# A change to a kernel

A Trainium2 kernel in Tile. Each change is traced through the code before it is run; then its result is given, and at the end why.

## The inputs

From the reference program:

~~~python
D_MODEL = 1024
BATCH = 1
SEQ = 256
DEPTH = 2
PLE_DIM = 256
N_EVEN = (DEPTH + 1) // 2
N_ODD = DEPTH // 2
DA_HEADS = 4
DA_HEAD_DIM = 64
DA_V_DIM = 2 * DA_HEAD_DIM
DA_QK_WIDTH = DA_HEADS * 2 * DA_HEAD_DIM
DA_WIDTH = DA_HEADS * DA_V_DIM
HG_HEADS = 4
HG_KDIM = 128
HG_VDIM = 128
HG_KWIDTH = HG_HEADS * HG_KDIM
HG_WIDTH = HG_HEADS * HG_VDIM
HG_CHUNK = 64
DL_HEADS = 16
DL_HEAD_DIM = D_MODEL // DL_HEADS
DL_PAIRS = ((128, 1), (512, 4), (2048, 16))
FFN_DIM = 4 * D_MODEL
ROPE_THETA = 500000.0
ROT_DIM = 64 // 4
ALPHA = (2 * DEPTH) ** 0.25
BETA = (8 * DEPTH) ** -0.25
LN_EPS = 1e-5
Q_BLOCK = 128
GRID_W = 64
CTX_LEN = 256
HEAD_DIM = 64
GLA_HEADS = 4
NA_HEADS = 6
SWA_HEADS = 6
SWA_KV_HEADS = 2
GLA_W = GLA_HEADS * HEAD_DIM
NA_W = NA_HEADS * HEAD_DIM
SWA_W = SWA_HEADS * HEAD_DIM
SWA_KV_W = SWA_KV_HEADS * HEAD_DIM
MIX_WIDTH = GLA_W + NA_W + SWA_W
GLA_RANK = 16
GLA_TAU = 16.0
GLA_CHUNK = 64
NA_KH = 8
NA_KW = 16
NA_QW = 16
NA_CB = NA_KW + NA_QW
def setup_inputs(seed=0):
    out = dict(first_inputs(seed))
    for name, value in second_inputs(seed + 1).items():
        if name != "x":
            out[name + "_2"] = value
    return out
def setup_inputs(seed=0):
    import zlib
    import numpy as np
    out = dict(_drawn_inputs(seed))
    spreads = {}
    factors = {'da_lambda': 8.0,
     'da_subln_g': 8.0,
     'hg_lb_logits': 8.0,
     'hg_norm_g': 8.0,
     'ple_norm_g': 4.135,
     'norm_mix_2': 4.272,
     'norm_ffn_2': 3.006,
     'gla_wa2_f_2': 2.898,
     'gla_norm_2': 8.0,
     'na_rpb_2': 8.0,
     'swa_sink_2': 8.0}
    for name, (base, spread) in spreads.items():
        noise = np.random.default_rng([zlib.crc32(name.encode()), seed]).standard_normal(out[name].shape)
        drawn = base * np.exp(spread * noise) if base else spread * noise
        out[name] = jnp.asarray(drawn.astype(out[name].dtype))
    for name, factor in factors.items():
        out[name] = (out[name] * factor).astype(out[name].dtype)
    return out
~~~

## The kernel

This version passes the check below. Parts that the changes do not touch are left out, as marked.

~~~python
import math
from contextlib import ExitStack
import numpy as np
import concourse.bass as bass
import concourse.tile as tile
from concourse import mybir
from concourse._compat import with_exitstack
F32 = mybir.dt.float32
F32R = mybir.dt.float32r
U32 = mybir.dt.uint32
AF = mybir.ActivationFunctionType
ALU = mybir.AluOpType
AX = mybir.AxisListType
P = 128
# ... lines 15 to 71 left out
    same = (s // 64) == (t // 64)
# ... lines 73 to 99 left out
def body(ctx: ExitStack, tc: tile.TileContext, A: dict, out: bass.AP):
    nc = tc.nc
    sb = ctx.enter_context(tc.tile_pool(name="sb", bufs=1))
    psp = ctx.enter_context(tc.tile_pool(name="psp", bufs=1, space=bass.MemoryType.PSUM))
    cnt = [0]
    def T(shape, dt, tag, bufs=1):
        cnt[0] += 1
        return sb.tile(list(shape), dt, name=f"{tag}_{cnt[0]}", tag=tag, bufs=bufs)
    PB = {"acc": 4, "sc": 2, "sm": 1, "fil": 1}
    def PT(tag, shape=(P, 512)):
        cnt[0] += 1
        return psp.tile(list(shape), F32, name=f"{tag}_{cnt[0]}", tag=tag, bufs=PB[tag])
# ... lines 112 to 116 left out
    def t2(shape, dt=F32):
        return T(shape, dt, "t2", NT2)
# ... lines 119 to 122 left out
    mm = nc.tensor.matmul
    V = nc.vector
# ... lines 125 to 128 left out
    x = [T([P, D], F32, "x", NX) for _ in range(2)]
# ... lines 130 to 146 left out
    def params():
        prow = T([P, CST_W - P], F32, "cst")[0:112, 0:P]
        V.memset(cT, 0.0)
        for i, n in enumerate(PRM):
# ... lines 151 to 153 left out
        pt = PT("fil")
# ... lines 155 to 180 left out
    def run(program):
        ws = stream["w"] = WeightStream([u for units, _ in program for u in units])
        for units, fn in program:
            fn(*[ws.get() for _ in units])
    def do(fn, *args):
        return ((), lambda: fn(*args))
    def weave(a, b, ahead=False):
        out, j = [], 0
        for i, it in enumerate(a):
            if not ahead:
                out.append(it)
            while j < len(b) and (j + 1) * len(a) <= (i + 1) * len(b):
                out.append(b[j])
                j += 1
            if ahead:
                out.append(it)
        return out + b[j:]
    def side_by_side(groups, side):
        n = sum(len(items) for _, items in groups)
        out, i, j = [], 0, 0
        for fine, items in groups:
            for a, it in enumerate(items):
                out.append(it)
# ... lines 204 to 213 left out
    def proj(w, kdim, chunks, xs, evac, t_outer=(), tag="acc", first=0):
        new = tag if callable(tag) else lambda: PT(tag)
# ... lines 216 to 224 left out
        for ci, (c0, n) in enumerate(chunks):
            units = [(w, 2 * ((u + first) % nu), 2, c0, n) for u in range(nu)]
            if ci in t_outer:
                def whole(*wts, ci=ci, n=n):
                    for i, x in enumerate(xs()):
                        ps = new()[:, 0:n]
# ... lines 231 to 233 left out
                items.append((units, whole))
            else:
                held = []
                for u in range(nu):
                    def part(wt, ci=ci, n=n, u=u, held=held):
                        x = xs()
                        if u == 0:
                            held.extend(new()[:, 0:n] for _ in x)
# ... lines 242 to 246 left out
                    items.append(([units[u]], part))
        return items
    def projT(w, kdim, c0, nb, xs, evac, tag="acc"):
        new = tag if callable(tag) else lambda shape: PT(tag, shape)
        held = []
        def part(wt, u):
            (wh, wl), xT = wt, xs.box["T"].both
            if u == 0:
                held.extend(new((P, 2, 256)) for _ in range((nb + 1) // 2))
            for kk in range(2):
                k = 2 * u + kk
                mh, ml = [m[:, k, :] for m in xT]
                for b in range(nb):
                    o = held[b // 2][:, b % 2, :]
                    bs = slice(b * P, (b + 1) * P)
                    mm(o, wh[:, kk, bs], mh, start=(k == 0 and b % 2 == 0), stop=False, skip_group_check=True)
                    mm(o, wh[:, kk, bs], ml, start=False, stop=False, skip_group_check=True)
                    mm(o, wl[:, kk, bs], mh, start=False, stop=(k == kdim - 1), skip_group_check=True)
# ... lines 265 to 267 left out
    def q4(ps):
        return ps.rearrange("p (k n) -> p k n", k=4)
    class Rot:
        def __init__(self, *tags):
            self.tags, self.i = tags, 0
        def __call__(self, shape=(P, 512)):
            self.i += 1
            return PT(self.tags[(self.i - 1) % len(self.tags)], shape)
    trot = Rot("sc")
# ... lines 277 to 284 left out
    def to_xT(src, xT, t, ps_of, g=None, b=None):
        for hf in range(2):
            p3 = q4(ps_of())
# ... lines 288 to 293 left out
            else:
                y = t2([P, 4, P])
                for j in range(4):
# ... lines 297 to 299 left out
                    else:
                        V.tensor_scalar(y[:, j, :], p3[:, j, :], g[:, k:k + 1], b[:, k:k + 1], ALU.mult, ALU.add)
                S.copy(ho, y)
                V.tensor_tensor(lo, y, ho, ALU.subtract)
    def rsqrt_eps(ms, n, eps, tag="st"):
        v = T([P, n], F32, tag + "a", 4)
        V.tensor_scalar(v, ms, eps, None, ALU.add)
# ... lines 307 to 313 left out
    def layer_norm(t, st, l, n, xT):
# ... lines 315 to 319 left out
        for hf in range(2):
            cs = slice(hf * 512, (hf + 1) * 512)
            S.activation(x[t][:, cs], x[t][:, cs], AF.Identity, bias=sh, scale=r)
        to_xT(x[t], xT, t, trot, PR(n + "_g", l), PR(n + "_b", l))
        for hf in range(2):
            cs = slice(hf * 512, (hf + 1) * 512)
            nc.gpsimd.tensor_tensor(x[t][:, cs], x[t][:, cs], st["g"][:, cs], ALU.mult)
            nc.gpsimd.tensor_tensor(x[t][:, cs], x[t][:, cs], st["b"][:, cs], ALU.add)
# ... lines 328 to 330 left out
    def rms_rstd(ms, tag, eps=1e-6):
        V.tensor_tensor(ms[:, 0:1], ms[:, 0:1], ms[:, 1:2], ALU.add)
# ... lines 333 to 350 left out
    def new_xT(tag, new=None, kd=KD):
        m = [(new or T)([P, kd, 2, P], F32R, *([] if new else [tag + i])) for i in "hl"]
        return XT(*[[q[:, :, t, :] for t in range(2)] for q in m], [q.rearrange("p k t n -> p k (t n)") for q in m])
    def small_xT():
        return XT(*[[c4([P, KD, P], F32R) for _ in range(2)] for _ in "hl"])
    def tiles_of(box):
        f = lambda: list(zip(box["T"].h, box["T"].l))
        f.box = box
        return f
    def rope1(tl, t, nh):
# ... lines 361 to 369 left out
        V.tensor_tensor(x2, w[:, 2], w[:, 3], ALU.add)
    def qkT_evac(ps, dst, t, scale, n):
# ... lines 372 to 375 left out
        pt = PT("sm")
# ... lines 377 to 380 left out
    def softmax_pair(ps, mask, nk):
        s = t2([P, 2, 256])
        mx = T([P, 2], F32, "mx", 4)
        sm = T([P, 2], F32, "sm_", 4)
        for c in range(2):
            V.tensor_tensor_reduce(s[:, c, 0:nk], ps[c][:, 0:nk], mask, 1.0, -3.0e38, ALU.add, ALU.max, mx[:, c:c + 1])
        V.tensor_scalar(mx, mx, -1.0, None, ALU.mult)
        for c in range(2):
            S.activation(s[:, c, 0:nk], s[:, c, 0:nk], AF.Exp, bias=mx[:, c:c + 1], accum_out=sm[:, c:c + 1])
        r = T([P, 2], F32, "rs", 4)
        V.reciprocal(r, sm)
        return s, r
    def pipeline(steps, *stages):
        got = {}
        def at(i):
            for n, f in enumerate(stages):
# ... lines 397 to 399 left out
    def even_mixer(xs, y, ynew):
        w = ("ev_w_in", 0)
        st, hgq, hgo, aTs, states = {}, {}, {}, {}, {}
        rot = Rot("sm", "sc", "sc")
        def setup():
# ... lines 405 to 413 left out
            V.tensor_scalar(lr[:, 2:3], lr[:, 2:3], -0.2, None, ALU.add)
# ... lines 415 to 427 left out
            V.tensor_tensor(m[:, 0, :], lg[:, 0, :], lg[:, 1, :], ALU.add)
            V.reciprocal(m[:, 0, :], m[:, 0, :])
            V.tensor_tensor(m[:, 0, :], lg[:, 0, :], m[:, 0, :], ALU.mult)
            V.tensor_scalar(m[:, 1, :], m[:, 0, :], -1.0, 1.0, ALU.mult, ALU.add)
            lbt = a4([P, 2, 512])
            for r in range(2):
                ps = q4(PT("sc"))
                for h in range(4):
                    mm(ps[:, h, :], ident[0:4, h:h + 1].to_broadcast([4, P]), m[:, r, :], start=True, stop=True)
                V.tensor_copy(q4(lbt[:, r, :]), ps)
# ... lines 438 to 440 left out
        def evac_hf(ci, t, ps):
            sg = t2([P, 512])
            S.activation(sg, ps, AF.Sigmoid)
            V.tensor_tensor(sg, sg, st["oml"], ALU.mult)
            V.tensor_tensor(sg, sg, st["lb"], ALU.add)
            V.tensor_scalar(st["kk"][:, t, :], sg, -1.0, 1.0, ALU.mult, ALU.add)
            S.activation(st["lf"][:, t, :], sg, AF.Ln)
        def evac_hq(ci, t, ps):
            S.activation(st["qq"][:, t, :], ps, AF.Silu)
        def hg1a(t):
            lf = st["lf"]
            e1, e2, e3, e4 = [t2([P, 4, P]) for _ in range(4)]
            p3 = q4(rot())
            for h in range(4):
                mm(p3[:, h, :], lf[:, t, h * P:(h + 1) * P], C("hM"), start=True, stop=True)
            S.activation(e1, p3, AF.Exp)
            S.activation(e2, p3, AF.Exp, scale=-1.0)
            p3 = q4(rot())
            for h in range(4):
                mm(p3[:, h, :], lf[:, t, h * P:(h + 1) * P], C("hU"), start=True, stop=True)
            S.activation(e3, p3, AF.Exp)
            pm = rot()
            mm(pm, C("hS"), lf[:, t, :], start=True, stop=True)
            S.activation(e4.rearrange("p h n -> p (h n)"), pm, AF.Exp)
            hgq[t] = [e1, e2, e3, e4]
        def hg1b(t):
            e1, e2, e3, e4 = hgq[t]
            p3 = q4(rot())
            for h in range(4):
                tr(p3[:, h, :], st["qq"][:, t, h * P:(h + 1) * P])
            V.tensor_tensor(e1, p3, e1, ALU.mult)
            dec = T([P, 4, 2], F32, "dec", 2)
            V.tensor_copy(dec, e3[:, :, 63:128:64])
            V.tensor_tensor(e3, p3, e3, ALU.mult)
            p3 = q4(rot())
            for h in range(4):
                tr(p3[:, h, :], st["kk"][:, t, h * P:(h + 1) * P])
            V.tensor_tensor(e2, p3, e2, ALU.mult)
            e4f = e4.rearrange("p h n -> p (h n)")
            V.tensor_tensor(e4f, st["kk"][:, t, :], e4f, ALU.mult)
            hgq[t].append(dec)
        def hg1c(t):
            e1, e2, e3, e4, dec = hgq[t]
            p3 = q4(rot())
            for h in range(4):
                mm(p3[:, h, :], e2[:, h, :], e1[:, h, :], start=True, stop=True)
            hgq[t] = (e3, e4.rearrange("p h n -> p (h n)"), dec, masked(p3, 0))
        def evac_hi(ci, t, ps):
            if t == 0:
                st["vv"] = a4([P, 2, 512])
            S.copy(st["vv"][:, t, :], ps)
        def hg2(t):
# ... lines 493 to 519 stand in the diff
        def out_norm(o3, t, gain, blk):
            r = head_rms(o3, 4, P, 1e-5, "h4")
            yy = t2([P, 4, P])
            V.tensor_tensor(yy, o3, r.unsqueeze(2).to_broadcast([P, 4, P]), ALU.mult)
            V.tensor_tensor(yy, yy, gain, ALU.mult)
            p3 = q4(rot())
            for h in range(4):
                tr(p3[:, h, :], yy[:, h, :])
            y["T"].put(blk, 4, t, p3)
        def evac_hg(ci, t, ps):
            gg = t2([P, 4, P])
            S.activation(gg.rearrange("p h n -> p (h n)"), ps, AF.Silu)
            V.tensor_tensor(gg, gg, st["hgg"].unsqueeze(1).to_broadcast([P, 4, P]), ALU.mult)
            out_norm(hgo[t], t, gg, 4)
        def evac_q(ci, t, ps):
            if t == 0:
                st["q"] = a4([P, 4, 256])
            qkT_evac(ps, st["q"], t, 0.125, 512)
        def evac_k(ci, t, ps):
            if t == 0:
                st["k"] = a4([P, 4, 256])
            qkT_evac(ps, st["k"], t, 1.0, 512)
        def evac_v(ci, t, ps):
            if t == 0:
                st["v"] = a4([P, 2, 512])
            S.copy(st["v"][:, t, :], ps)
        def da1(h, t):
            ps = [PT("sc") for _ in range(2)]
            nk = P * (t + 1)
            for c in range(2):
                r = slice(64 * c, 64 * c + 64)
                mm(ps[c][:, 0:nk], st["q"][r, h, t * P:(t + 1) * P], st["k"][r, h, 0:nk], start=True, stop=True)
            s, r = softmax_pair(ps, C("causal")[:, 256 - nk:256], nk)
            V.tensor_tensor(r[:, 1:2], r[:, 1:2], st["nlam"], ALU.mult)
            V.tensor_scalar(s[:, 1, 0:nk], s[:, 1, 0:nk], r[:, 1:2], None, ALU.mult)
            V.scalar_tensor_tensor(s[:, 0, 0:nk], s[:, 0, 0:nk], r[:, 0:1], s[:, 1, 0:nk], ALU.mult, ALU.add)
            return (s,)
        def da2(h, t, s):
            if h == 0:
                aTs[t] = a4([P, 4, P * (t + 1)])
            pt = PT("sm")
            for j in range(t + 1):
                tr(pt[:, j * P:(j + 1) * P], s[:, 0, j * P:(j + 1) * P])
            V.tensor_copy(aTs[t][:, h, :], pt[:, 0:P * (t + 1)])
        def da_out(t):
            va = st["v"]
            o3 = q4(PT("acc"))
            for h in range(4):
                for j in range(t + 1):
                    mm(o3[:, h, :], aTs[t][:, h, j * P:(j + 1) * P], va[:, j, h * P:(h + 1) * P],
                       start=(j == 0), stop=(j == t))
            out_norm(o3, t, st["subg"].unsqueeze(1).to_broadcast([P, 4, P]), 0)
# ... lines 572 to 586 left out
    def odd_mixer(xs, y, ynew):
        w = ("od_w_in", 0)
        st = {}
        rot = Rot("acc")
# ... lines 591 to 602 left out
        def one(half, hp, t):
            q, k = st["q", half], st["k", half]
            nk = P * (t + 1)
            ps = [PT("sc") for _ in range(2)]
            for c in range(2):
                r = slice(64 * c, 64 * c + 64)
                mm(ps[c][:, 0:nk], q[r, hp, t * P:(t + 1) * P], k[r, hp, 0:nk], start=True, stop=True)
# ... lines 610 to 613 left out
        def two(half, hp, t, s):
            nk = P * (t + 1)
            pt = rot()
# ... lines 617 to 626 left out
        def three(half, hp, t, pT):
            v = st["v", half]
            o = PT("acc")
            for j in range(t + 1):
                for c in range(2):
                    hs = slice((2 * hp + c) * 64, (2 * hp + c) * 64 + 64)
                    mm(o[64 * c:64 * c + 64, 0:P], v[:, j, hs], pT[:, c, j, :], start=(j == 0), stop=(j == t))
            y["T"].put(4 * half + hp, 1, t, o[:, 0:P].unsqueeze(1))
        def group(half, j0, t_outer=()):
            out = []
            for i, kind in enumerate("qkv"):
# ... lines 638 to 640 left out
        steps = pipeline([(half, hp, t) for half in range(2) for hp in range(4) for t in range(2)], one, two, three)
# ... lines 642 to 647 left out
    def block1_layer(l, xT, done, side):
# ... lines 649 to 653 left out
        def evac_out(ci, t, ps):
            cs = slice(ci * 512, (ci + 1) * 512)
            if ci == 0 and t == 0:
                xT2["T"] = new_xT(tags[0])
            V.scalar_tensor_tensor(x[t][:, cs], x[t][:, cs], ALPHA, ps, ALU.mult, ALU.add)
# ... lines 659 to 664 left out
        hid, acc, pss = {}, {}, {}
        NG = 8
        def up_part(g, u, wt):
            wh, wl = wt
            if u == 0:
                pss[g] = [PT("sc", (P, 2, 256)) for _ in range(2)]
            for b in range(4):
                o = pss[g][b // 2][:, b % 2, :]
                for kk in range(2):
                    k = 2 * u + kk
                    bs = slice(b * P, (b + 1) * P)
                    mh, ml = [m[:, k, :] for m in xT2["T"].both]
                    mm(o, wh[:, kk, bs], mh, start=(k == 0 and b % 2 == 0), stop=False, skip_group_check=True)
                    mm(o, wh[:, kk, bs], ml, start=False, stop=False, skip_group_check=True)
                    mm(o, wl[:, kk, bs], mh, start=False, stop=(k == 7), skip_group_check=True)
            if u == 3:
                hh, hl = a4([P, 4, 256], F32R), a4([P, 4, 256], F32R)
                for i, ps in enumerate(pss.pop(g)):
# ... lines 683 to 688 left out
        def down_part(g, hs, *us):
            hh, hl = hid[g]
            if 0 in hs:
                acc[g] = [[PT("acc") for _ in range(2)] for _ in range(2)]
            for t in range(2):
                ts_ = slice(t * P, (t + 1) * P)
                for n in range(2):
                    o = acc[g][t][n]
                    for i, h in enumerate(hs):
# ... lines 698 to 703 left out
                    if 1 in hs:
                        (last if g == NG - 1 else add)(g, t, n, o)
        def add(g, t, n, o):
            cs = slice(n * 512, (n + 1) * 512)
            if g == 0:
                V.scalar_tensor_tensor(x[t][:, cs], x[t][:, cs], ALPHA, o, ALU.mult, ALU.add)
            else:
                V.tensor_tensor(x[t][:, cs], x[t][:, cs], o, ALU.add)
        def last(g, t, n, o):
            with tc.high_priority(offset=URG):
                add(g, t, n, o)
# ... lines 715 to 721 left out
        def down(g, *hss):
            return [([(w2, 4 * g + 2 * h, 2, 512 * n, 512) for h in hs for n in range(2)],
                     lambda *us, hs=hs: down_part(g, hs, *us)) for hs in hss]
# ... lines 725 to 731 left out
        def ple_in():
            st["pl"] = bcast_row(A["ple_norm_g"][l])
            pT["T"] = new_xT(None, t2, 2)
            for t in range(2):
                pr = t2([P, 256])
                nc.sync.dma_start(pr, A["p"][l, 0, t * P:(t + 1) * P, :])
                ps = PT("sm")
# ... lines 739 to 742 left out
                e.append(a4([P, D]))
                ms.append(T([P, 2], F32, "plms", 2))
        def evac_p(ci, t, ps):
            cs = slice(ci * 512, (ci + 1) * 512)
            S.copy(e[t][:, cs], ps)
            j = t2([P, 512])
            S.activation(j, ps, AF.Square, scale=1.0 / 32.0, accum_out=ms[t][:, ci:ci + 1])
            if ci == 1:
                V.tensor_tensor(ms[t][:, 0:1], ms[t][:, 0:1], ms[t][:, 1:2], ALU.add)
                r = rsqrt_eps(ms[t][:, 0:1], 1, 1e-5, "pl")
                V.scalar_tensor_tensor(e[t], e[t], r, st["pl"], ALU.mult, ALU.mult)
        def evac_g(ci, t, ps):
            cs = slice(ci * 512, (ci + 1) * 512)
            sg = t2([P, 512])
            S.activation(sg, ps, AF.Sigmoid)
            V.tensor_tensor(sg, sg, e[t][:, cs], ALU.mult)
            V.tensor_tensor(x[t][:, cs], x[t][:, cs], sg, ALU.add)
# ... lines 760 to 774 left out
    def modulation(l, box, js):
        st = {}
        def part(j, u):
# ... lines 778 to 780 left out
            if u == 0:
                st[j] = PT("fil")
# ... lines 783 to 795 left out
                nc.gpsimd.dma_start(bm[s:P:32, :], A["b_mod_2"][l, j * D:(j + 1) * D].rearrange("(g n) -> g n", g=4))
            V.tensor_tensor(bm, ps[:, 0:256], bm, ALU.add)
            if j in (2, 5):
                box[j] = bm
            else:
                pf = PT("fil")
                for cb in range(2):
                    mm(pf[:, cb * 8:cb * 8 + 8], bm[:, cb * P:(cb + 1) * P], C("sel"), start=True, stop=True)
                V.tensor_copy(mf[:, j, :, :].rearrange("p s (g c) -> p s g c", c=2),
                              pf[:, 0:16].rearrange("p (c s g) -> p s g c", c=2, s=2))
                if j in (1, 4):
                    ng = PR("norm_mix_2" if j == 1 else "norm_ffn_2", l)
                    for s in range(2):
                        V.scalar_tensor_tensor(mf[:, j, s, :], mf[:, j, s, :], 1.0, ng, ALU.add, ALU.mult)
        return [do(part, j, u) for j in js for u in range(4)]
    def gate_row(bm, s, new=None):
        gt = T([P, D], F32, "bc", 2) if new is None else new([P, D])
        for hf in range(2):
            pg = PT("fil")
            for g in range(2):
                c = s * 4 + 2 * hf + g
                mm(pg[:, g * 256:(g + 1) * 256], C("sel")[:, c:c + 1].to_broadcast([P, P]), bm, start=True, stop=True)
            V.tensor_copy(gt[:, hf * 512:(hf + 1) * 512], pg)
        return gt
    def rms_scaled(xt, s, new, ms=None):
        if ms is None:
            ms = T([P, 2], F32, "cms", 2)
            for hf in range(2):
                sq_half(xt, hf, ms)
        r = rms_rstd(ms, "c" if s else "")
        n = new([P, D])
        V.tensor_scalar(n[:, 0:512], xt[:, 0:512], r, None, ALU.mult)
        S.activation(n[:, 512:1024], xt[:, 512:1024], AF.Copy, scale=r)
        return n
    crot = Rot("fil")
    def mod_xT(n, xT, t, s, mf, j):
        to_xT(n, xT, t, crot if s else trot, mf[:, j + 1, s, :], mf[:, j, s, :])
    def rms_mod(xt, xT, t, s, mf, j, new, ms=None):
        mod_xT(rms_scaled(xt, s, new, ms), xT, t, s, mf, j)
    def half_ms(st, t, ci):
        if ci == 0:
            st["ms", t] = T([P, 2], F32, "ms", 4)
        sq_half(x[t], ci, st["ms", t])
        return st["ms", t]
    class Stream:
        def __init__(self, s):
            self.s = s
            self.ctx = s == 1
            self.p = "c" if self.ctx else ""
            self.big = c4 if self.ctx else a4
            self.tmp = Rot("fil") if self.ctx else Rot("acc")
# ... lines 847 to 852 stand in the diff
        nc.gpsimd.dma_start(pr["glan"], A["gla_norm_2"][l].partition_broadcast(P))
        w2 = T([33, 512], F32, "w2c")
        V.memset(w2, 0.0)
        nc.gpsimd.dma_start(w2[0:16, 0:256], A["gla_wa2_f_2"][l])
        nc.gpsimd.dma_start(w2[16:32, 256:512], A["gla_wa2_b_2"][l])
        nc.gpsimd.dma_start(w2[32:33, 0:256], A["gla_ba_f_2"][l].unsqueeze(0))
        nc.gpsimd.dma_start(w2[32:33, 256:512], A["gla_ba_b_2"][l].unsqueeze(0))
        pr["w2"] = w2
        sk = T([P, 6], F32, "sink_", 2)
        nc.gpsimd.dma_start(sk, A["swa_sink_2"][l].partition_broadcast(P))
        pr["sink"] = sk
    def gla(e, pr, init, need_out):
        rot = e.tmp
        la_, ep_, en_, dec_, aT_, css, states, fin = {}, {}, {}, {}, {}, {}, {}, {}
        def decays(t):
            ps = rot()
            mm(ps, e.zT[:, t, :], pr["w2"], start=True, stop=True)
            la = t2([P, 512])
            ab = t2([P, 512])
            V.tensor_copy(la, ps)
            V.scalar_tensor_tensor(ab, la, -1.0, la, ALU.mult, ALU.max)
            S.activation(ab, ab, AF.Exp, scale=-1.0)
            S.activation(ab, ab, AF.Ln, bias=1.0)
            V.scalar_tensor_tensor(la, la, 0.0, ab, ALU.min, ALU.subtract)
            la_[t] = la
        def sums(t):
            la = la_.pop(t)
            pb = rot()
            p4 = pb.rearrange("p (d h n) -> p d h n", d=2, h=2)
            for d in range(2):
                for hp in range(2):
                    mm(p4[:, d, hp, :], la[:, d * 256 + hp * P:d * 256 + (hp + 1) * P], C("gU")[:, d * P:(d + 1) * P],
                       start=True, stop=True)
            ep = t2([P, 2, 2, P])
            S.activation(ep, p4, AF.Exp)
            ep_[t] = ep
            if need_out:
                en_[t] = t2([P, 2, 2, P])
                S.activation(en_[t], p4, AF.Exp, scale=-1.0)
            pe = rot()
            for d in range(2):
                mm(pe[:, d * 256:(d + 1) * 256], C("gS")[:, d * P:(d + 1) * P], la[:, d * 256:(d + 1) * 256],
                   start=True, stop=True)
            ke = t2([P, 2, 256])
            S.activation(ke, pe.rearrange("p (d n) -> p d n", d=2), AF.Exp)
            V.tensor_tensor(ke, ke, (e.qk[:, t, 256:512] if need_out else e.qk[:, t, :]).unsqueeze(1).to_broadcast([P, 2, 256]), ALU.mult)
            dec = T([P, 2, 2, 2], F32, e.p + "gd", 2)
# ... lines 900 to 912 stand in the diff
                css[2 * t + c] = cc
        def scores(t):
            ep, en = ep_[t], en_.pop(t)
            p5 = rot().rearrange("p (a h n) -> p a h n", a=2, h=2)
            for a in range(2):
                for hp in range(2):
                    tr(p5[:, a, hp, :], e.qk[:, t, a * 256 + hp * P:a * 256 + (hp + 1) * P])
            for d in range(2):
# ... lines 921 to 932 stand in the diff
                aT_[t].append(a)
        def chain():
            for d in range(2):
                order = range(4) if d == 0 else range(3, -1, -1)
                cur = init()[d] if init is not None else None
                for n in order:
                    t, c = divmod(n, 2)
                    states[d, n] = cur
                    last = n == order[-1]
                    if last and not e.ctx:
                        break
                    ns = T([P, 2, 64], F32, f"cf{d}") if last else T([P, 2, 64], F32, "gs", 6)
                    if cur is None:
                        V.tensor_copy(ns, css[n][:, d])
                    else:
                        for hp in range(2):
                            V.scalar_tensor_tensor(ns[:, hp, :], cur[:, hp, :], dec_[t][:, d, hp, c:c + 1],
                                                   css[n][:, d, hp, :], ALU.mult, ALU.add)
                    cur = ns
                fin[d] = cur
            e.fin = fin
# ... lines 954 to 971 stand in the diff
                S.activation(junk, op[h % 2][:, h // 2, :], AF.Square, scale=0.125, accum_out=ms[:, h:h + 1])
            rr = rsqrt_eps(ms, 4, 1e-6, "g4st")
            yy = T([P, 4, 64], F32, "cgy", 2) if e.ctx else t2([P, 4, 64])
            for c in range(2):
                V.tensor_tensor(yy[:, c:4:2, :], op[c], rr[:, c:4:2].unsqueeze(2).to_broadcast([P, 2, 64]), ALU.mult)
            yf = yy.rearrange("p a b -> p (a b)")
            V.tensor_tensor(yf, yf, e.sg[:, t, :], ALU.mult)
            e.gy[t] = yf
        if not need_out:
            return [do(decays if i[0] == "d" else sums, int(i[1])) for i in "d0 s0 d1 s1".split()] + [do(chain)]
        go = {"d": decays, "s": sums, "c": scores, "o": outputs}
        return [do(chain) if i == "h" else do(go[i[0]], int(i[1]))
                for i in ("d0 s0 d1 s1 h c0 o0 c1 o1" if e.ctx else "d0 s0 c0 d1 s1 h o0 c1 o1").split()]
    def gla_out(e, y):
        for t in range(2):
            p3 = e.tmp()[:, 0:256].rearrange("p (k n) -> p k n", k=2)
            for j in range(2):
                tr(p3[:, j, :], e.gy[t][:, j * P:(j + 1) * P])
            y["T"].put(0, 2, t, p3)
    def rope2(src, t, nh, dst):
        c = C("c2")[:, 32 * t:32 * t + 32].unsqueeze(1).to_broadcast([P, nh, 32])
        s = C("s2")[:, 32 * t:32 * t + 32].unsqueeze(1).to_broadcast([P, nh, 32])
        w = t2([P, 2, nh, 32])
        a1, a2 = src[:, :, 0:32], src[:, :, 32:64]
        V.tensor_tensor(w[:, 0], a1, c, ALU.mult)
        V.tensor_tensor(w[:, 1], a2, s, ALU.mult)
        V.tensor_tensor(dst[:, :, 0:32], w[:, 0], w[:, 1], ALU.subtract)
        V.tensor_tensor(w[:, 0], a1, s, ALU.mult)
        V.tensor_tensor(w[:, 1], a2, c, ALU.mult)
        V.tensor_tensor(dst[:, :, 32:64], w[:, 0], w[:, 1], ALU.add)
    def attention(e, pr, l, hps, ctxkv, y):
        W = 256 if e.ctx else 512
        nkt = W // P
        nbt = {}
        def one(hp, t):
            na = hp < 3
            hs = 2 * hp - 6
            sink = None if na else pr["sink"][:, hs:hs + 2]
            ts_ = slice(t * P, (t + 1) * P)
            if na and not e.ctx:
# ... lines 1012 to 1018 stand in the diff
                r = slice(64 * c, 64 * c + 64)
                if na:
                    q, ks = e.nq[r, hp, ts_], [x_.nk[r, hp, :] for x_ in (e, ctxkv) if x_ is not None]
# ... lines 1022 to 1031 stand in the diff
            else:
                s = [t2([P, W]) for _ in range(2)]
            for c in range(2):
                if e.ctx:
                    V.reduce_max(mx[:, 0, c:c + 1], ps[c][:, 0:W], AX.X)
                else:
                    V.tensor_tensor_reduce(s[c][:, 256:W], ps[c][:, 256:W], zero.to_broadcast([P, 256]), 1.0, -3.0e38, ALU.add,
                                           ALU.max, mx[:, 1, c:c + 1])
                    nb = nbt[0][:, c, t, :] if na else (C("causal") if t == 0 else C("swa"))
                    V.tensor_tensor_reduce(s[c][:, 0:256], ps[c][:, 0:256], nb, 1.0, mx[:, 1, c:c + 1], ALU.add, ALU.max,
                                           mx[:, 0, c:c + 1])
            m = mx[:, 0, :]
            if not na:
                V.tensor_tensor(m, m, sink, ALU.max)
            V.tensor_scalar(m, m, -1.0, None, ALU.mult)
            for c in range(2):
                S.activation(s[c], ps[c][:, 0:W] if e.ctx else s[c], AF.Exp, bias=m[:, c:c + 1], accum_out=sm[:, 0, c:c + 1])
            if not na:
                V.tensor_tensor(sm[:, 2, :], sink, m, ALU.add)
                S.activation(sm[:, 2, :], sm[:, 2, :], AF.Exp)
                V.tensor_tensor(sm[:, 0, :], sm[:, 0, :], sm[:, 2, :], ALU.add)
            V.reciprocal(sm[:, 0, :], sm[:, 0, :])
            for c in range(2):
                V.tensor_scalar(s[c], s[c], sm[:, 0, c:c + 1], None, ALU.mult)
            return (s,)
        def two(hp, t, s):
            if e.ctx or hp < 3:
                pTs = t2([P, 2, W]) if e.ctx else [t2([P, W]) for _ in range(2)]
            else:
                pTs = T([P, D], F32, "fr" if l == 0 else "bc", 2).rearrange("p (c w) -> p c w", c=2)
            pTs = [pTs[:, c, :] for c in range(2)] if not isinstance(pTs, list) else pTs
            for c in range(2):
                pt = e.pt()
                for j in range(nkt):
                    tr(pt[:, j * P:(j + 1) * P], s[c][:, j * P:(j + 1) * P])
                if c == 0:
                    S.copy(pTs[c], pt[:, 0:W])
                else:
                    V.tensor_copy(pTs[c], pt[:, 0:W])
            return (pTs,)
        def three(hp, t, pTs):
            o = PT("acc")
            for j in range(nkt):
                src = e if j < 2 else ctxkv
                for c in range(2):
                    if hp < 3:
                        vv = src.nv[:, j % 2, (2 * hp + c) * 64:(2 * hp + c + 1) * 64]
                    else:
                        kv = (2 * hp - 6 + c) // 3
                        vv = src.sv[:, j % 2, kv * 64:(kv + 1) * 64]
                    mm(o[64 * c:64 * c + 64, 0:P], vv, pTs[c][:, j * P:(j + 1) * P], start=(j == 0), stop=(j == nkt - 1))
            y["T"].put(2 + hp, 1, t, o[:, 0:P].unsqueeze(1))
        return pipeline([(hp, t) for hp in hps for t in range(2)], one, two, three)
    def in_chunks(e, pr, w, xs, need_q, tag="acc"):
# ... lines 1086 to 1090 left out
        def qk(ci, t, ps):
            if t == 0:
                e.qk = e.big([P, 2, 512])
            S.copy(e.qk[:, t, 0:512] if need_q else e.qk[:, t, 256:512], ps)
# ... lines 1095 to 1102 left out
        def znv(ci, t, ps):
            if t == 0:
                e.zT = T([33, 2, P], F32, e.p + "zT")
                V.memset(e.zT[32:33], 1.0)
                e.nv = T([P, 2, 384], F32, "ck2") if e.ctx else e.big([P, 2, 384])
# ... lines 1108 to 1113 left out
        def heads_of(name, scale):
            def f(ps):
                dst = T([P, 3, 256], F32, "ck1") if e.ctx and name == "nk" else e.big([P, 3, 256])
# ... lines 1117 to 1120 left out
        def sq(ci, t, ps):
# ... lines 1122 to 1125 left out
            if not e.ctx:
# ... lines 1127 to 1130 left out
        def skv(ci, t, ps):
# ... lines 1132 to 1138 left out
            if not e.ctx:
# ... lines 1140 to 1145 left out
        cols = dict(qk=(0, 512, qk), vg=(512, 512, vg), znv=(ZNV, 416, znv), sq=(2208, 384, sq), skv=(2592, 256, skv))
        if not need_q:
            def kv(ci, t, ps):
                if t == 0:
                    e.qk, e.v = t2([P, 2, 256]), t2([P, 2, 256])
                S.copy(e.qk[:, t, :], ps[:, 0:256])
# ... lines 1152 to 1154 left out
        if e.ctx:
# ... lines 1156 to 1162 left out
    def ctx_first(pr, box):
# ... lines 1164 to 1172 left out
        first = [chunk(n) for n in ("qk", "vg", "znv")]
# ... lines 1174 to 1183 left out
        def evac(ci, t, ps):
            cs = slice(ci * 512, (ci + 1) * 512)
            w = t2([P, 512])
            V.tensor_tensor(w, ps, cy["g"][:, cs], ALU.mult)
            V.tensor_tensor(xc[t][:, cs], xc[t][:, cs], w, ALU.add)
        second = [do(start)] + attention(e, pr, 0, range(6), None, cy) + [do(load)]
        second += [proj(("w_out_2", 0), 8, [c], tiles_of(cy), lambda ci, t, ps, i=i: evac(i, t, ps))
                   for i, c in enumerate(HALVES)]
        return e, [do(norm, 0), do(norm, 1)], first, second
    def block2_layer(l, xT, pr, box, ce, done, side):
# ... lines 1194 to 1200 left out
        dense = [it for n in ("skv", "sq", "vg", "qk") for it in chunk(n)]
# ... lines 1202 to 1206 left out
        def evac(ci, t, ps):
            cs = slice(ci * 512, (ci + 1) * 512)
            v = t2([P, 512])
            V.tensor_tensor(v, ps, st["g1"][:, cs], ALU.mult)
            V.tensor_tensor(x[t][:, cs], x[t][:, cs], v, ALU.add)
# ... lines 1212 to 1226 left out
        hid, pss, acc = {}, {}, {}
        def up_part(g, m, u, wt):
            wh, wl = wt
            if m == 0 and u == 0:
                pss[g] = [PT("sc", (P, 2, 256)) for _ in range(2)]
            for b in range(2):
                o = pss[g][m][:, b, :]
                bs = slice(b * P, (b + 1) * P)
                for kk in range(4):
                    k = 4 * u + kk
                    mh, ml = [m[:, k, :] for m in xT2["T"].both]
                    mm(o, wh[:, kk, bs], mh, start=(k == 0 and b == 0), stop=False, skip_group_check=True)
                    mm(o, wh[:, kk, bs], ml, start=False, stop=False, skip_group_check=True)
                    mm(o, wl[:, kk, bs], mh, start=False, stop=(k == 7), skip_group_check=True)
# ... lines 1241 to 1248 left out
        def down_part(gs, *us):
            hs = [hid.pop(g) for g in gs]
            if 0 in gs:
                acc["y"] = [[PT("acc") for _ in range(2)] for _ in range(2)]
            if NG - 1 in gs:
                st["g2"] = gate_row(box[5], 0)
            for t in range(2):
                ts_ = slice(t * P, (t + 1) * P)
                for n in range(2):
                    cs = slice(n * 512, (n + 1) * 512)
                    o = acc["y"][t][n]
                    for i, (g, (hh, hl)) in enumerate(zip(gs, hs)):
# ... lines 1261 to 1265 left out
                    if NG - 1 in gs:
                        with tc.high_priority(offset=URG):
                            v = t2([P, 512])
                            V.tensor_tensor(v, o, st["g2"][:, cs], ALU.mult)
                            V.tensor_tensor(x[t][:, cs], x[t][:, cs], v, ALU.add)
                            done(t, n)
        def up(g):
            return [([(wt, 4 * u, 4, 256 * g, 256)], lambda t_, m=m, u=u: up_part(g, m, u, t_))
                    for m, wt in enumerate((wg, wu)) for u in range(2)]
# ... lines 1275 to 1282 left out
        prog += [it for _, b_ in blocks[:n] for it in b_] + side_by_side(blocks[n:], side["ffn"])
        return prog + side["pre"] + down(NG - 2, NG - 1) + side["end"]
    def ctx_ffn(box):
        wg, wu, wd = ("w_gate_2", 0), ("w_up_2", 0), ("w_down_2", 0)
        NG = DFF // 256
        cx, hid, pss, acc = {}, {}, {}, {}
        urot = Rot("fil", "acc")
        ns = {}
        def norm(t):
            ns[t] = rms_scaled(xc[t], 1, lambda shape: T(shape, F32, "bc", 2))
        def norm_xT(t):
            if t == 0:
                cx["T"] = new_xT("x")
            mod_xT(ns.pop(t), cx["T"], t, 1, box["mf"], 3)
        def up_part(g, m, u, wt):
# ... lines 1298 to 1300 left out
            for b in range(2):
                o = pss[g, m][:, b, :]
                bs = slice(b * P, (b + 1) * P)
                for kk in range(4):
                    k = 4 * u + kk
                    mh, ml = [q[:, k, :] for q in cx["T"].both]
                    mm(o, wh[:, kk, bs], mh, start=(k == 0 and b == 0), stop=False, skip_group_check=True)
                    mm(o, wh[:, kk, bs], ml, start=False, stop=False, skip_group_check=True)
                    mm(o, wl[:, kk, bs], mh, start=False, stop=(k == 7), skip_group_check=True)
# ... lines 1310 to 1320 left out
        def down_part(g, *us):
            h = hid.pop(g)
            if g == 0:
                acc["c"] = [a4([P, D]) for _ in range(2)]
            for t in range(2):
                ts_ = slice(t * P, (t + 1) * P)
                for n in range(2):
                    cs = slice(n * 512, (n + 1) * 512)
                    wh, wl = us[n]
                    o = PT("acc")
# ... lines 1331 to 1334 left out
                    if g == 0:
                        V.tensor_copy(acc["c"][t][:, cs], o)
                    else:
                        V.tensor_tensor(acc["c"][t][:, cs], acc["c"][t][:, cs], o, ALU.add)
            if g == NG - 1:
                g2 = gate_row(box[5], 1)
                for t in range(2):
                    V.tensor_tensor(acc["c"][t], acc["c"][t], g2, ALU.mult)
                    V.tensor_tensor(xc[t], xc[t], acc["c"][t], ALU.add)
        def up(g):
            return [([(wt, 4 * u, 4, 256 * g, 256)], lambda t_, m=m, u=u: up_part(g, m, u, t_))
                    for m, wt in enumerate((wg, wu)) for u in range(2)]
# ... lines 1347 to 1352 left out
    def ctx_last(ce, pr, box):
# ... lines 1354 to 1358 left out
        chunk = in_chunks(ce, pr, ("w_in_2", 1), tiles_of(cx), False, Rot("sm", "fil"))
        late = in_chunks(ce, pr, ("w_in_2", 1), tiles_of(cx), False, Rot("acc"))
# ... lines 1361 to 1366 left out
    xTs = [{} for _ in range(4)]
    def to_next(i):
        st = {}
        def done(t, ci):
# ... lines 1371 to 1379 left out
            else:
                o = [t2([P, 512]) for _ in range(2)]
# ... lines 1382 to 1391 left out
    def begin():
        params()
        for _ in range(4):
# ... lines 1395 to 1408 left out
    L = lambda ns: flat([cl[n] for n in ns])
    G = lambda ns: [it for n in ns for it in ([cl[n]] if n[0] != "g" and n != "norm" else cl[n])]
# ... lines 1411 to 1424 left out
def layout(inputs):
# ... lines 1426 to 1436 left out
    for n, units in PLAN.items():
        w = arrays[n]
        cols = lambda c, m: slice(c, c + m) if isinstance(c, int) else np.concatenate([np.arange(a, a + b) for a, b in c])
# ... lines 1440 to 1457 left out
~~~

## The check

Each version is built for the chip and then run in the instruction-level simulator with its race detector on. The run must end, and the outputs must be finite and agree with the reference within bounds. A version can fail by a data race, a semaphore race, a deadlock, NaN or inf, wrong values, a read of memory that it has not written, or a refusal by the build. The simulator fills memory that was never written with NaN and refuses most reads of bytes that still belong to an earlier tile. Tile gives a tile its slot at its first write; tiles of one tag take their slots in the order in which the code first writes them, while other ready work may be reordered; a deadlock over slots is found when the kernel is built. The race detector takes semaphore waits and drains, with what follows from them, as order. Queue order serves between TensorE's matmuls and transposes, except in the row-tile case below; on another engine it does not order a compute instruction's write after an earlier compute instruction's read, whatever the distance. It also counts as data races, when nothing orders them, two engines on one PSUM bank and 32-partition quadrant, reads included; two matmuls from different row tiles of one tiling mode into one bank and quadrant; and two Pool instructions in which different Q7 cores both read or both write the same 16 partitions, the cores being counted from each operand's start partition. A wait on an engine's compute instruction covers its earlier compute instructions. Most reads of SBUF or PSUM bytes last written under another tensor's name are refused, padding included.

## Change 1, to the kernel above

~~~diff
--- before.py
+++ after.py
@@ -493,27 +493,29 @@
             qo, kst, dec, aT = hgq[t]
             vv = st["vv"]
             o3 = q4(PT("acc"))
-            for c in range(2):
-                n = 2 * t + c
-                r = slice(64 * c, 64 * c + 64)
-                for h in range(4):
-                    hs = slice(h * P, (h + 1) * P)
-                    mm(o3[r, h, :], aT[r, h, r], vv[r, t, hs], start=True, stop=(n == 0))
-                    if n > 0:
-                        mm(o3[r, h, :], qo[:, h, r], states[n][:, h, :], start=False, stop=True)
-                if n < 3:
-                    c3 = q4(rot())
+            for h in range(4):
+                mm(o3[:, h, :], aT[:, h, :], vv[:, t, h * P:(h + 1) * P], start=(h == 0), stop=False, skip_group_check=True)
+            ns_ = [n for n in (2 * t, 2 * t + 1) if n < 3]
+            c3s = [q4(rot()) for _ in ns_]
+            for h in range(4):
+                for n, c3 in zip(ns_, c3s):
+                    r = slice(64 * (n % 2), 64 * (n % 2) + 64)
+                    mm(c3[:, h, :], kst[r, h * P:(h + 1) * P], vv[r, t, h * P:(h + 1) * P], start=True, stop=True)
+            for n, c3 in zip(ns_, c3s):
+                ns = t2([P, 4, P])
+                if n == 0:
+                    V.tensor_copy(ns, c3)
+                else:
                     for h in range(4):
-                        hs = slice(h * P, (h + 1) * P)
-                        mm(c3[:, h, :], kst[r, hs], vv[r, t, hs], start=True, stop=True)
-                    ns = t2([P, 4, P])
-                    if n == 0:
-                        V.tensor_copy(ns, c3)
-                    else:
-                        for h in range(4):
-                            V.scalar_tensor_tensor(ns[:, h, :], states[n][:, h, :], dec[:, h, c:c + 1], c3[:, h, :],
-                                                   ALU.mult, ALU.add)
-                    states[n + 1] = ns
+                        V.scalar_tensor_tensor(ns[:, h, :], states[n][:, h, :], dec[:, h, n % 2:n % 2 + 1], c3[:, h, :],
+                                               ALU.mult, ALU.add)
+                states[n + 1] = ns
+            for h in range(4):
+                for c in range(2):
+                    r = slice(64 * c, 64 * c + 64)
+                    if 2 * t + c:
+                        mm(o3[r, h, :], qo[:, h, r], states[2 * t + c][:, h, :], start=False, stop=(h == 3),
+                           skip_group_check=True)
             oo = t2([P, 4, P])
             S.copy(oo, o3)
             hgo[t] = oo
@@ -847,6 +849,7 @@
             self.htmp = self.tmp if self.ctx else Rot("fil")
             self.sc = ("sm", "fil") if self.ctx else ("sc", "sc")
             self.pt = Rot("acc") if self.ctx else Rot("sm", "acc")
+            self.pair = (Rot("fil"), Rot("acc")) if self.ctx else (Rot("acc"), Rot("acc"))
             self.gy = {}
     def layer2_params(l, pr):
         pr["glan"] = T([P, 256], F32, "glan")
@@ -900,13 +903,14 @@
             V.tensor_copy(dec[:, 0], ep[:, 0, :, 63:128:64])
             V.tensor_copy(dec[:, 1], ep[:, 1, :, 0:128:64])
             dec_[t] = dec
-            for c in range(2):
-                r = slice(64 * c, 64 * c + 64)
-                cs = rot().rearrange("p (d h n) -> p d h n", d=2, h=2)
-                for d in range(2):
-                    for hp in range(2):
-                        mm(cs[:, d, hp, :], ke[r, d, hp * P:(hp + 1) * P], e.v[r, t, hp * P:(hp + 1) * P],
+            cs2 = [new().rearrange("p (d h n) -> p d h n", d=2, h=2) for new in (e.pair if need_out else (Rot("sm"), Rot("fil")))]
+            for d in range(2):
+                for hp in range(2):
+                    for c in range(2):
+                        r = slice(64 * c, 64 * c + 64)
+                        mm(cs2[c][:, d, hp, :], ke[r, d, hp * P:(hp + 1) * P], e.v[r, t, hp * P:(hp + 1) * P],
                            start=True, stop=True)
+            for c, cs in enumerate(cs2):
                 cc = T([P, 2, 2, 64], F32, "gcs", 4)
                 V.tensor_copy(cc[0:64], cs[0:64, :, :, 0:64])
                 V.tensor_copy(cc[64:128], cs[64:128, :, :, 64:128])
@@ -921,12 +925,13 @@
                 V.scalar_tensor_tensor(ep[:, d], p5[:, 0], 0.125, ep[:, d], ALU.mult, ALU.mult)
                 V.tensor_tensor(en[:, d], p5[:, 1], en[:, d], ALU.mult)
             aT_[t] = []
-            for c in range(2):
-                r = slice(64 * c, 64 * c + 64)
-                pa = rot().rearrange("p (d h n) -> p d h n", d=2, h=2)
-                for d in range(2):
-                    for hp in range(2):
-                        mm(pa[:, d, hp, :], en[r, d, hp, :], ep[r, d, hp, :], start=True, stop=True)
+            pa2 = [new().rearrange("p (d h n) -> p d h n", d=2, h=2) for new in e.pair]
+            for d in range(2):
+                for hp in range(2):
+                    for c in range(2):
+                        r = slice(64 * c, 64 * c + 64)
+                        mm(pa2[c][:, d, hp, :], en[r, d, hp, :], ep[r, d, hp, :], start=True, stop=True)
+            for pa in pa2:
                 a = t2([P, 2, 2, P])
                 nc.gpsimd.memset(a, 0.0)
                 V.copy_predicated(a, msk().unsqueeze(2).to_broadcast([P, 2, 2, P]), pa)
@@ -954,18 +959,19 @@
         def outputs(t):
             op = [PT("acc")[:, 0:128].rearrange("p (k n) -> p k n", k=2) for _ in range(2)]
             ep = ep_[t]
-            for c in range(2):
-                r = slice(64 * c, 64 * c + 64)
+            for h in range(4):
+                for d in range(2):
+                    mm(op[h % 2][:, h // 2, :], aT_[t][h % 2][:, d, h // 2, :], e.v[:, t, h * 64:(h + 1) * 64],
+                       start=(h < 2 and d == 0), stop=False, skip_group_check=True)
+            for d in range(2):
                 for h in range(4):
                     hr = slice(64 * (h % 2), 64 * (h % 2) + 64)
-                    vs = e.v[:, t, h * 64:(h + 1) * 64]
-                    ops = [(aT_[t][h % 2][:, d, h // 2, r], vs) for d in range(2)]
-                    for d in range(2):
+                    for c in range(2):
+                        r = slice(64 * c, 64 * c + 64)
                         s0 = states[d, 2 * t + c]
                         if s0 is not None:
-                            ops.append((ep[hr, d, h // 2, r], s0[hr, h // 2, :]))
-                    for i, (a, b) in enumerate(ops):
-                        mm(op[h % 2][r, h // 2, :], a, b, start=(i == 0), stop=(i == len(ops) - 1))
+                            mm(op[h % 2][r, h // 2, :], ep[hr, d, h // 2, r], s0[hr, h // 2, :], start=False,
+                               stop=(d == 1 and h > 1), skip_group_check=True)
             ms = T([P, 4], F32, "g4ms", 2)
             junk = t2([P, 64])
             for h in range(4):
@@ -1012,7 +1018,7 @@
                 if t == 0:
                     nbt[0] = T([P, 2, 2, 256], F32, "fr", 2)
                     nc.sync.dma_start(nbt[0], A["na_bias"][l, hp])
-            ps = []
+            ps, qks = [], []
             mx = T([P, 2, 2], F32, e.p + "mx2", 3)
             sm = T([P, 3, 2], F32, e.p + "sm2", 3)
             for c in range(2):
@@ -1022,10 +1028,11 @@
                 else:
                     kv = (hs + c) // 3
                     q, ks = e.sq[r, hp - 3, ts_], [x_.sk[r, kv, :] for x_ in (e, ctxkv) if x_ is not None]
-                p = PT(e.sc[c])
-                for i, kk in enumerate(ks):
-                    mm(p[:, i * 256:(i + 1) * 256], q, kk, start=True, stop=True)
-                ps.append(p)
+                ps.append(PT(e.sc[c]))
+                qks.append([(q, kk) for kk in ks])
+            for i, pair in enumerate(zip(*qks)):
+                for p, qk in zip(ps, pair):
+                    mm(p[:, i * 256:(i + 1) * 256], *qk, start=True, stop=True)
             if e.ctx:
                 sp = t2([P, 2, W])
                 s = [sp[:, c, :] for c in range(2)]
~~~

### Trace

**1. The diff, hunk by hunk.**
- `hg2`: intra-chunk matmuls into `o3` (tag "acc") become full 128-row with `start=(h == 0)`; state products go to `c3s` (`rot` = "sm","sc","sc"), allocated together; the `qo` matmuls move last.
- `Stream`: new `self.pair`, tags ("fil","acc") for ctx, ("acc","acc") otherwise.
- `sums`: both `cs2` tiles are live together, matmuls interleaved over `c`; tags from `e.pair` or ("sm","fil").
- `scores`: the same for `pa2`, from `e.pair`.
- `outputs`: `aT_` matmuls become full-row into `op[0]`, `op[1]` ("acc"); state matmuls follow.
- `attention.one`: both `ps` allocated first, score matmuls interleaved over `c`.

**2. Written-bits in `o3`.** `o3` is one bank, [128,4,128] fp32, head h at columns 128h..128h+127. The Trainium skill, PSUM page, states that a start matmul clears the bits of the whole bank on the quadrants it writes, and that a matmul without start overwrites where the bit is clear and adds where it is set. h=0 writes 128 partitions with start, clearing all four quadrants. h=1,2,3 find clear bits, overwrite and set them. Does a start intervene before the `qo` matmuls? The only ones go to `c3s`, which are other live tiles and other banks. So `mm(o3[r, h, :], qo[:, h, r], states[...], start=False)` adds. t=0: c=0 is skipped, c=1 adds `states[1]`. t=1: `states[2]` and `states[3]` are added. These are the old terms.

**3. Full `aT[:, h, :]` instead of `aT[r, h, r]`.** The product now includes the cross-chunk blocks. Are they zero and written? `aT` is `masked(p3, 0)`; the body of `masked` is left out. The printed mask line is `same = (s // 64) == (t // 64)`, and the printed counterpart in `scores` is `nc.gpsimd.memset(a, 0.0)` followed by `copy_predicated` over the whole tile, which leaves zeros outside the mask. `vv[:, t, :]` is fully written by `S.copy(st["vv"][:, t, :], ps)`. The printed lines show no fault; the helper itself cannot be confirmed.

**4. Row tiles in `hg2`.** The check counts two row tiles of one tiling mode in one bank and quadrant as a race. `kst[r]` with r=0:64 goes to `c3s[0]` and r=64:128 to `c3s[1]`. Can they be one bank? `rot` yields ("sm","sc"), ("sc","sc") or ("sc","sm"); "sc" has 2 slots and "sm" never comes twice in a row, so there are two banks. Each head is a closed start/stop matmul, which clears bits and keeps data. All matmuls into `o3` have K=128 from partition 0, one row tile. The old code's mix of row tiles in `o3` is gone.

**5. State order and slots in `hg2`.** t=0: `ns_=[0,1]`; n=0 copies to `states[1]`; n=1 reads `states[1]`, `dec[:, h, 1:2]`, writes `states[2]`. t=1: `ns_=[2]`; reads `states[2]`, `dec[:, h, 0:1]`, writes `states[3]`. `n % 2` equals the old `c`. The `qo` matmuls come after both assignments. The `c3s` slots were last held by tiles whose readers are traced earlier (`da1`, `da2`), and are released by the vector ops before the `qo` matmuls. The `t2` allocations keep their number and order: two `ns`, then `oo`. No cycle appears.

**6. `sums`, latent stream.** `rot` is "acc": `pb`, `pe`, then `cs2[0]`, `cs2[1]`. `pb` and `pe` are released by their `Exp` activations, which need nothing from `cs2`. The peak need rises from one free "acc" slot to two of four. Can holders exceed two across items? `proj` keeps `held` with one tile per token tile, two; `projT` holds `(nb + 1) // 2`, two for three blocks. `outputs` already takes two "acc" tiles at once in this same list. Two plus two is four. The program lines that interleave these items are left out.

**7. `sums` and `scores`, ctx stream.** `e.pair` = ("fil","acc"). "fil" has one slot: `pb`, `pe`, `cs2[0]` follow one another, each released by its reader, as before. New is one "acc" slot. Does a holder keep all four? In `block1_layer.down_part`, `acc[g]` takes four when `0 in hs` and frees them when `1 in hs`; a split call would hold four across items. But ctx items already take "acc": `outputs` two, `self.pt = Rot("acc")`, `three` one, `urot`. `outputs` o0 sits between c0 and c1 in "d0 s0 d1 s1 h c0 o0 c1 o1". The placement of s0 and s1 relative to a split `down_part` is left out. This is the open risk, and no printed line shows a cycle.

**8. `need_out` false.** The tags are "sm" and "fil", one slot each. `ctx_last` uses `Rot("sm", "fil")` for `chunk`, whose `held` would occupy both across parts, but `sums` reads `e.qk` and `e.v`, written by those chunks' evacuations, and already needed "fil". "sm" users in `da2` and `qkT_evac` release within their item. Row tiles c=0 and c=1 land in different banks.

**9. `gcs` and `pa2` readers.** `cc` tiles are written c=0, then c=1, and `css[2 * t + c] = cc` stays inside the new loop; four tiles for four slots, unchanged. `aT_[t].append(a)` runs for `pa2[0]`, then `pa2[1]`, so the index is still `h % 2`. Each `pa` has all four (d, hp) regions written before `copy_predicated` reads it.

**10. `outputs`.** `op[0]`: h=0,d=0 starts on 128 partitions, columns 0:64; d=1 adds; h=2,d=0 finds columns 64:128 clear and overwrites; d=1 adds. `op[1]` is the same with h=1,3. The old code already contracted over all 128 rows of `aT_`, so joining the two `r` halves changes nothing in value. State matmuls add onto set bits. `hr` depends on `h % 2`, as does the bank, so each bank sees one K=64 row tile; the K=128 matmuls belong to another tiling mode. With `init` None, `states[0,0]` and `states[1,3]` are skipped; at t=1, d=1, c=1 rows 64:128 get no stop. The Trainium skill, PSUM page, states that the last flag has no observable effect, and every one of these matmuls carries `skip_group_check=True`.

**11. `attention.one`.** `zip(*qks)`: i=0 gives (c0,c1) on own keys, i=1 on `ctxkv` keys. `ps[0]` and `ps[1]` come from ("sc","sc") with two slots or ("sm","fil"); both were already live until the softmax. Each bank receives one row tile, with columns 256i..256i+255 as before.

**12. Weighing.** Bits, indices and row tiles close on printed lines. No certain fault is found. A build-time deadlock over "acc" slots (steps 6, 7) is possible only through unseen interleaving, and ranks above a group complaint over stop flags. The riskiest new access is the start-less first write to heads 1 to 3 of `o3`, closed by `start=(h == 0)` on a 128-partition output. The version is expected to pass.

Verdict before the run: it passes the check (chance of passing: 77 in 100).

### Result

The version passed the check. It also gave the right result on a Trainium2 chip.

## Why change 1 passed

A near version deadlocked:

~~~text
DeadlockException: Deadlock detected!
Tile bm_3376_17236 (needed by I-17237, InstMemset from kernel.py::796) is waiting for a slot of tag 'bm' of pool 'sb' (bufs=1); all of that tag's slots are held by bm_3306_16887.
Tile fr_3197_16413 (needed by I-16414, InstDMACopy from kernel.py::1020) is waiting for a slot of tag 'fr' of pool 'sb' (bufs=2); all of that tag's slots are held by fr_3101_16007, fr_3147_16191.
Tile acc_2869_14737 (needed by I-14739, InstMatmult from kernel.py::911) is waiting for a slot of tag 'acc' of pool 'psp' (bufs=4); all of that tag's slots are held by acc_2663_13474, acc_2664_13475, acc_2665_13476, acc_2666_13477.
[cut]
~~~

From that version to this one:

~~~diff
--- before.py
+++ after.py
@@ -904,5 +904,5 @@
             V.tensor_copy(dec[:, 1], ep[:, 1, :, 0:128:64])
             dec_[t] = dec
-            cs2 = [new().rearrange("p (d h n) -> p d h n", d=2, h=2) for new in e.pair]
+            cs2 = [new().rearrange("p (d h n) -> p d h n", d=2, h=2) for new in (e.pair if need_out else (Rot("sm"), Rot("fil")))]
             for d in range(2):
                 for hp in range(2):
@@ -1019,5 +1019,5 @@
                     nbt[0] = T([P, 2, 2, 256], F32, "fr", 2)
                     nc.sync.dma_start(nbt[0], A["na_bias"][l, hp])
-            ps = []
+            ps, qks = [], []
             mx = T([P, 2, 2], F32, e.p + "mx2", 3)
             sm = T([P, 3, 2], F32, e.p + "sm2", 3)
@@ -1029,8 +1029,9 @@
                     kv = (hs + c) // 3
                     q, ks = e.sq[r, hp - 3, ts_], [x_.sk[r, kv, :] for x_ in (e, ctxkv) if x_ is not None]
-                p = PT(e.sc[c])
-                for i, kk in enumerate(ks):
-                    mm(p[:, i * 256:(i + 1) * 256], q, kk, start=True, stop=True)
-                ps.append(p)
+                ps.append(PT(e.sc[c]))
+                qks.append([(q, kk) for kk in ks])
+            for i, pair in enumerate(zip(*qks)):
+                for p, qk in zip(ps, pair):
+                    mm(p[:, i * 256:(i + 1) * 256], *qk, start=True, stop=True)
             if e.ctx:
                 sp = t2([P, 2, W])
~~~

The risk was PSUM slots: `sums` now keeps two `cs2` tiles live, and "acc" has four slots. The line that keeps it right is `(e.pair if need_out else (Rot("sm"), Rot("fil")))`.

The near version had `for new in e.pair`, so a context stream took ("fil", "acc") even with `need_out` false. In its message, `acc_2869_14737` (I-14739, the `mm(cs2[c]...)` in `sums`) waits while `acc_2663_13474` to `acc_2666_13477` hold all four slots. Four consecutive tiles match `[[PT("acc") for _ in range(2)] for _ in range(2)]`. They are likely `acc["y"]` in `block2_layer`, taken at `0 in gs` and read only at `NG - 1 in gs`. The same expression stands in `block1_layer`, but there `add` reads the tiles without a "fil" tile.

The message is cut, so the way back is inferred. Likely the "gcs" tile for c=1 cannot be written, and the next `sums` then holds the one "fil" slot behind it. `gate_row(box[5], 0)` needs "fil" before `acc["y"]` can be read and freed. The 'bm' and 'fr' waits are likely consequences. The diff's other hunk only reorders the score matmuls in `attention.one`; it asks for the same tiles of the same tags and does not touch this wait.

The rule comes from the check and the message: tiles of one tag are first written in code order, and a tile waits while every slot is held. The same four holders stand in the passing version, where this path asks for no "acc" slot. The accumulation into `o3` and `op` holds as traced, and the chip run was right.

The trace in hindsight. Step 8 covered the deciding line but treated ("sm", "fil") as a risk to clear, not as the protection. Steps 6 and 7 suspected "acc" slots, yet missed `acc["y"]`, four tiles held from `0 in gs` to `NG - 1 in gs`. Step 12 named `o3` as riskiest; the near run points to slots.

Step 5, "two `ns`, then `oo`", is false at t=1, where `ns_` is [2] and there is one.

Step 3 rested on the left-out `masked`. Steps 5 to 8 rested on left-out interleaving. The pass settles these: `masked` gives usable cross-chunk blocks, no slot cycle exists, and the missing stop is accepted.

To carry over. When a change makes two PSUM tiles live at once in work that is interleaved with other work, list every place that holds all slots of the new tag across items, such as a four-tile accumulator. Check each caller path, `need_out` false included, against those holders.
